# Hybrid attention and delta-rule block followed by a mixture-of-experts layer

A Trainium2 kernel in raw Bass, and a series of changes to it. Each change is traced through the code, then its result is given.

The kernel runs one transformer block over 512 tokens: normalised projections, windowed attention with sinks, a gated delta-rule branch, an output projection, and a top-4 expert layer over 32 experts. Each engine has its own instruction stream inside one `nc.Block()`, and semaphores reached through `S_` order the streams by count. The delta-rule branch inverts a triangular matrix per chunk in six levels of four steps, passing products through `PS[4]` and `PS[5]` to `P1` and through `PS[6]` and `PS[0]` to the vector engine, which updates `T` and `U`. Routing then builds block lists and gates by matmuls and transposes, and the expert loop uses `PS[0]` as `GPS` and `PS[1]` as `DPS`. SBUF regions and PSUM banks are reused heavily under new names, so a semaphore count has to separate the last read of one use from the first write of the next.

## The inputs

The reference program's inputs, by name, type and shape:

~~~text
x: float32 [1, 512, 1024]
norm_mix_w: float32 [1, 1024]
w_in: float32 [1, 1024, 2824]
attn_q_norm_w: float32 [1, 64]
attn_k_norm_w: float32 [1, 64]
attn_sinks: float32 [1, 8]
dn_conv_w: float32 [1, 4, 1536]
dn_a_log: float32 [1, 4]
dn_dt_bias: float32 [1, 4]
dn_out_norm_w: float32 [1, 128]
w_out: float32 [1, 1024, 1024]
norm_ffn_w: float32 [1, 1024]
router_w: float32 [1, 1024, 32]
router_b: float32 [1, 32]
expert_w_gate_up: float32 [1, 32, 1024, 2048]
expert_b_gate_up: float32 [1, 32, 2048]
expert_w_down: float32 [1, 32, 1024, 1024]
expert_b_down: float32 [1, 32, 1024]
~~~

## The kernel

This version passes the check below. Parts that the changes do not touch are left out, as marked.

~~~python
from contextlib import ExitStack
import numpy as np
import concourse.bass as bass
from concourse import mybir
from concourse.alu_op_type import AluOpType as ALU
ACT = mybir.ActivationFunctionType
AX = mybir.AxisListType
F32 = mybir.dt.float32
I32 = mybir.dt.int32
U32 = mybir.dt.uint32
P = 128
D = 1024
S = 512
NT = S // P
KD = D // P
HA, DH, KV = 8, 64, 2
HP = HA // KV
CH = 64
NCH = S // CH
HD = 4
NE, TOPK = 32, 4
EPS = 1e-6
BT = 32
MAXB = S * TOPK // BT + NE
QW = 256
ROWS = S * 4
PAD_ROW = ROWS
NC = QW // 32
LIMIT, ALPHA = 7.0, 1.702
SLABS = [(0, 256), (256, 256), (512, 256), (2304, 260), (2564, 260)] + [(768 + 256 * i, 256) for i in range(6)]
SLABW = 260
NSL = 3
TOKU = 5 * NT
CHU = 12
LEVELS = [2, 4, 8, 16, 32, 64]
def hybrid_block(nc, x, norm_mix_w, w_in, qn_w, kn_w, sinks, conv_w, a_log, dt_bias, out_norm_w, w_out,
                 norm_ffn_w, router_w, router_b, w_gu, b_gu, w_dn, b_dn, out):
    ctx = ExitStack()
    with ctx:
        def sb(name, cols, dt=F32):
            return ctx.enter_context(nc.sbuf_tensor(name, [P, cols], dt))
        sems = {}
        def S_(name):
            if name not in sems:
                sems[name] = ctx.enter_context(nc.semaphore(name))
            return sems[name]
        acc_d = out.rearrange("t (j n) -> (t j) n", j=4)
        hn_d = nc.dram_tensor("hn_scratch", (ROWS, QW), F32).ap()
        WE = [sb("W0", 24576), sb("W1", 24576)]
        W0, W1 = WE
        GUW = [w[:, 0:16384].rearrange("p (k n) -> p k n", k=KD) for w in WE]
        DNW = [w[:, 16384:24576].rearrange("p (k n) -> p k n", k=KD) for w in WE]
        ident = sb("ident", P)
        XG = sb("XG", QW)
        XT = sb("XT", 2 * P)
        GU = sb("GU", 2 * QW)
        SIG = sb("SIG", QW)
        AT = sb("AT", 2 * P)
        Y = sb("Y", QW)
        BGU = [sb("BGU0", 2 * QW), sb("BGU1", 2 * QW)]
        BDN = [sb("BDN0", QW), sb("BDN1", QW)]
        IDX = sb("IDX", MAXB + 1, U32)
        IDXC = sb("IDXC", 2, U32)
        IDXS = sb("IDXS", 1, U32)
        LASTB = sb("LASTB", NE + 1, I32)
        GATE = sb("GATE", 4 * TOPK)
        SM = sb("SM", 416)
        def small(at, n):
            return SM[:, at:at + n]
        SSX, RSX = small(0, 4), small(4, 4)
        SSA, RNA = small(8, 40), small(48, 40)
        MXS, MNEG, ESK, DEN, RDEN = [small(88 + 4 * i, 4) for i in range(5)]
        SKT = small(108, 4)
        KWT = small(112, 64)
        AL, DTB = small(176, 4), small(180, 4)
        GV, SPT, SPM = small(184, 16), small(200, 16), small(216, 16)
        BETA = small(232, 16)
        GC, GLC = small(248, 16), small(264, 16)
        NGC = small(200, 16)
        EG, EGD, EGL = small(280, 16), small(296, 16), small(312, 16)
        SSQ, RSQ = small(328, 32), small(360, 32)
        SSO, RSO = small(392, 16), small(392, 16)
        SSH, RSH = small(408, 4), small(412, 4)
        FWT = small(112, KD)
        X = W0[:, 0:4096].rearrange("p (t n) -> p t n", t=NT)
        CV = [W0[:, 512 * i:512 * i + 512] for i in range(2)]
        SG = [W0[:, 1024 + 512 * i:1536 + 512 * i] for i in range(2)]
        ST = [W0[:, 2048 + 512 * i:2560 + 512 * i] for i in range(2)]
        SGZ = [W0[:, 3072:3584], W0[:, 3584:4096]]
        UT = W0[:, 4096:8192].rearrange("p (k n) -> p k n", k=KD)
        SL = [W0[:, 8192 + i * KD * SLABW:8192 + (i + 1) * KD * SLABW].rearrange("p (k n) -> p k n", k=KD) for i in range(NSL)]
        AQ = W0[:, 14432:17504].rearrange("p (t n) -> p t n", t=NT)
        QNT = W0[:, 17504:19552].rearrange("p (c h q) -> p c h q", c=NCH, h=HP)
        KNT = W0[:, 19552:20064]
        AVS = W0[:, 20064:20448].rearrange("p (i n) -> p i n", i=3)
        MSK = [W0[:, 20480 + P * i:20608 + P * i] for i in range(7)]
        TRIU = W0[:, 21376:21504]
        ONES = W0[:, 21504:21632]
        NEGM = W0[:, 21632:21760]
        STATE = W0[:, 21760:22272]
        WO1 = W0[:, 16384:20480].rearrange("p (k n) -> p k n", k=4)
        QTM, KTM, VTM = [W1[:, 2048 * i:2048 * i + 2048].rearrange("p (t h n) -> p t h n", t=NT, h=HD)
                         for i in range(3)]
        OB = W1[:, 4096:6144].rearrange("p (t n) -> p t n", t=NT)
        WO0 = W1[:, 0:4096].rearrange("p (k n) -> p k n", k=4)
        DZ = W1[:, 6144:8224].rearrange("p (t n) -> p t n", t=NT)
        CAT = W1[:, 20480:24576].rearrange("p (k n) -> p k n", k=KD)
        def slot(i, c):
            if c >= 2:
                at = 512 * (2 * i + c - 2)
                return W0[:, at:at + 512]
            n = 2 * i + c
            return W1[:, 8224 + 512 * n:8736 + 512 * n] if n < 23 else W0[:, 22272 + 512 * (n - 23):22784 + 512 * (n - 23)]
        names = ["KH", "KB", "QN", "QE", "KBEG", "KTE", "VB", "KHT", "KBT", "QET", "QNT", "DEC", "LT"]
        B = [{n: slot(i, c) for i, n in enumerate(names)} for c in range(NT)]
        for b in B:
            b.update(INT=b["KH"], CT=b["KB"], P1=b["QN"], USOL=b["QE"], U=b["KHT"], T=b["KBT"], WT=b["QNT"], VN=b["DEC"])
        STATES = [STATE, B[0]["T"]]
        QNB = [W1[:, 8224 + 640 * i:8864 + 640 * i] for i in range(2)]
        PB = [W1[:, 9504 + 512 * i:10016 + 512 * i] for i in range(2)]
        PT = W1[:, 10528:11040]
        SQA = W1[:, 11040:11680]
        NW = W1[:, 11680:12704]
        CWR = W1[0:48, 12704:12832]
        CW = W0[:, 23808:23856]
        ZNW = W0[:, 23856:23984]
        SQD = SGZ
        HNT = [W1[:, 4096 + D * i:4096 + D * i + D].rearrange("p (k n) -> p k n", k=KD) for i in range(2)]
        HN = [W1[:, 6144 + D * i:6144 + D * i + D] for i in range(2)]
        H = [W1[:, at:at + D] for at in (9216, 10240, 11264, 8192)]
        FW = W0[:, 22272:23296]
        RW = W0[:, 23296:23552].rearrange("p (k n) -> p k n", k=KD)
        RB = W0[:, 23552:23584]
        LG = W0[:, 23584:23712].rearrange("p (t n) -> p t n", t=NT)
        MX8 = W0[:, 23712:23744].rearrange("p (t n) -> p t n", t=NT)
        MI8 = W0[:, 23744:23776].bitcast(U32).rearrange("p (t n) -> p t n", t=NT)
        MIF = W0[:, 23776:23808].rearrange("p (t n) -> p t n", t=NT)
        RT = W0[:, 20480:22272]
        OH = RT[:, 0:512].rearrange("p (t k e) -> p t k e", t=NT, k=TOPK)
        MASK = RT[:, 512:640].rearrange("p (t e) -> p t e", t=NT)
        IO32 = RT[:, 640:672]
        IOB = RT[:, 800:800 + MAXB + 1]
        ONE32 = RT[:, 900:932]
        STRU = RT[:, 932:1060]
        ONER = RT[:, 1060:1188]
        TOKM = RT[:, 1188:1192]
        PJ, PM4 = RT[:, 1192:1193], RT[:, 1193:1194]
        PJI, PMI = RT[:, 1194:1195].bitcast(I32), RT[:, 1195:1196].bitcast(I32)
        LPAD = RT[:, 1428:1428 + MAXB + 1]
        RK, TPOS, BLK = [RT[:, 1196 + 16 * i:1212 + 16 * i] for i in range(3)]
        RKI = RT[:, 1276:1292].bitcast(I32)
        NBF, BEF, BSF = [RT[:, 1292 + 32 * i:1324 + 32 * i] for i in range(3)]
        NBI = RT[:, 1388:1420].bitcast(I32)
        GSUM, GREC = RT[:, 1420:1424], RT[:, 1424:1428]
        MSUM = RT[:, 1556:1620].rearrange("p (t e) -> p t e", t=2)
        BASE = RT[:, 1620:1748].rearrange("p (t e) -> p t e", t=NT)
        LISTS = W1[:, 20480:24576]
        OHB = LISTS[:, 0:512].rearrange("p (t k e) -> p t k e", t=NT, k=TOPK)
# ... lines 159 to 161 left out
        GATEB = ident[:, 0:MAXB + 1]
        XGV = XG[:, :].rearrange("p (f c) -> p c f", c=NC)
        XTV = XT[:, :].rearrange("p (c f) -> p c f", c=NC)
        ACTV = GU[:, 0:QW].rearrange("p (f c) -> p c f", c=NC)
        ATV = AT[:, :].rearrange("p (c f) -> p c f", c=NC)
        PS = [ctx.enter_context(nc.psum_tensor(f"PS{i}", [P, 512], F32))[:, :] for i in range(4)]
        PSC = ctx.enter_context(nc.psum_tensor("PSC", [P, 2, 512], F32))
        PS += [PSC[:, 0, :], PSC[:, 1, :]]
        PS += [ctx.enter_context(nc.psum_tensor(f"PS{i}", [P, 512], F32))[:, :] for i in (6, 7)]
        PA = PS[0:2]
        TA, TB, AO, XP = PS[2], PS[3], PS[6], PS[7]
        RANKS = PS[6][:, 0:NT * NE].rearrange("p (t e) -> p t e", t=NT)
        COUNT = PS[7][:, 0:NE]
        LISTP, GATEP = PS[3][:, 0:MAXB + 1], PS[2][:, 0:MAXB + 1]
        LGP = [PS[5][:, 0:NE], PS[4][:, 0:NE]]
        GPS, DPS, RPS = PS[0], PS[1][:, 0:QW], PS[6][:, 0:P]
        def bc(v, n):
            a = v.shape[1]
            return v.rearrange("p (a o) -> p a o", o=1).to_broadcast([P, a, n])
        def bm(v, a):
            return v.rearrange("p (o n) -> p o n", o=1).to_broadcast([v.shape[0], a, v.shape[1]])
        def h4(v):
            return v.rearrange("p (h n) -> p h n", h=HD)
        def even(v, lv):
            return v.rearrange("p (h b two s) -> p h b two s", h=HD, two=2, s=LEVELS[lv])[:, :, :, 0, :]
        def compact(v, lv):
            return v[:, 0:HD * P // 2].rearrange("p (h b s) -> p h b s", h=HD, s=LEVELS[lv])
        def within(i, most, why):
            return i if isinstance(i, int) else nc.s_assert_within(i, 0, most, skip_runtime_bounds_check_because=why)
        block = ctx.enter_context(nc.Block())
        def rep(v, n=P):
            return v.partition_broadcast(n)
        NORM_AT = {6: (0,), 7: (1,), 8: (2,), 9: (3, 4), 10: (5, 6, 7)}
        EARLY = 11
        @block.sync
        def _(sp):
            def biases(e, p):
                sp.dma_start(BGU[p][0:P:32, :].rearrange("p (g n) -> p g n", g=2),
                             b_gu[e].rearrange("(g j n) -> j g n", g=2, j=4)).then_inc(S_(f"bias_in{p}"), 16)
                sp.dma_start(BDN[p][0:P:32, :], b_dn[e].rearrange("(j n) -> j n", j=4)).then_inc(S_(f"bias_in{p}"), 16)
            def gu_part(e, p, parts, through=None):
                for q in parts:
                    if through is not None:
                        sp.wait_ge(S_(f"gu_read{q}" if q < 3 else "gu_ps"), through)
                    sp.dma_start(GUW[p][:, 2 * q:2 * q + 2, :],
                                 w_gu[e].rearrange("(p k) n -> p k n", p=P)[:, 2 * q:2 * q + 2, :]).then_inc(S_(f"gu_in{p}{q}"), 16)
            def dn_part(e, p, parts, through=None):
                for q in parts:
                    if through is not None:
                        sp.wait_ge(S_("dn_read"), through) if q == 0 else sp.wait_ge(S_("d_ps"), through + 1)
                    sp.dma_start(DNW[p][:, 4 * q:4 * q + 4, :],
                                 w_dn[e].rearrange("(p k) n -> p k n", p=P)[:, 4 * q:4 * q + 4, :]).then_inc(S_(f"dn_in{p}{q}"), 16)
# ... lines 214 to 282 left out
            def reload(e, p):
                through = sp.value_load(LASTB[0:1, bass.ds(e - 2, 1)], min_val=0, max_val=MAXB - 1) + 1
                gu_part(e, p, range(4), through)
                dn_part(e, p, range(2), through)
                sp.wait_ge(S_("y_free"), e - 1)
                biases(e, p)
# ... lines 289 to 335 left out
            def below_diagonal(c, lv):
                g.tensor_tensor(h4(B[c]["CT"]), h4(B[c]["LT"]), bm(MSK[lv + 1], HD), ALU.mult).then_inc(S_("ct"), 1)
# ... lines 338 to 373 left out
            def next_gather(i):
                g.wait_ge(S_("xt_ready"), i)
                g.wait_ge(S_("gathered"), i * 16)
                gather(i)
# ... lines 378 to 401 left out
        def _(a):
            def ut_copies(t):
                for half in range(2):
                    n = 2 * t + half
                    a.wait_ge(S_("ut_ps"), n + 1)
                    a.activation(UT[:, 4 * half:4 * half + 4, t * P:(t + 1) * P], h4(PS[2 + half]), ACT.Copy).then_inc(S_("ut_ready"), 1)
            def tok_unit(n):
                s, t = n // NT, n % NT
                w = SLABS[s][1]
                dst = AQ[:, t, 256 * s:256 * s + 256] if s < 3 else DZ[:, t, 260 * (s - 3):260 * (s - 3) + 260]
                a.wait_ge(S_("proj_ps"), n + 1)
                a.activation(dst, PA[n % 2][:, 0:w], ACT.Copy).then_inc(S_("tok_evac"), 1)
# ... lines 414 to 442 left out
            def qk_copies(t):
                a.wait_ge(S_("qk_ps"), t + 1)
                a.activation(QNT[:, 2 * t:2 * t + 2, :, :].rearrange("p c h q -> p h c q"),
                             TA.rearrange("p (h c q) -> p h c q", h=4, c=2), ACT.Copy)
                a.activation(KNT[:, t * P:(t + 1) * P], TB[:, 0:P], ACT.Copy).then_inc(S_("kt_ready"), 1)
            qk_copies(0)
            qk_copies(1)
            def square(n):
                a.wait_ge(S_("tm_evac"), 4 * (n // NT + 1))
                a.wait_ge(S_("z_done"), NT)
                if n >= 2:
                    a.wait_ge(S_("ssq"), n - 1)
                a.activation(h4(SQD[n % 2]), [QTM, KTM][n // NT][:, n % NT, :, :], ACT.Square).then_inc(S_("sq_done"), 1)
# ... lines 456 to 470 left out
            for i in range(CHU + 2):
# ... lines 472 to 499 left out
                if 2 <= i:
# ... lines 501 to 503 left out
                    dst = [QTM, KTM, VTM][sub][:, :, hd, :]
                    a.activation(dst, h4(XP), ACT.Copy).then_inc(S_("tm_evac"), 1)
                if 2 <= i < NCH + 2:
                    n = i - 2
                    a.wait_ge(S_("pv_ps"), n + 1)
                    a.activation(CAT[:, 0:4, n * CH:(n + 1) * CH], AO[:, 0:256].rearrange("p (h q) -> p h q", h=4), ACT.Copy).then_inc(S_("att_out"), 1)
                for n in NORM_AT.get(i, ()):
                    square(n)
# ... lines 512 to 515 left out
            def t0_copy(c):
                a.wait_ge(S_("t0_ps"), c + 1)
                a.activation(B[c]["T"], PS[c % 2], ACT.Copy).then_inc(S_("t_ready"), 1)
            t0_copy(0)
            t0_copy(1)
            for m in range(len(LEVELS) * NT):
                lv, bank, p1 = m // NT, PS[4 + m % 2], B[m % NT]["P1"]
                a.wait_ge(S_("p1_ps"), m + 1)
                if lv < 4:
                    a.activation(p1[:, 0:HD * 64], bank[:, 0:HD * 64], ACT.Copy).then_inc(S_("p1_ready"), 1)
                elif lv == 4:
                    a.activation(p1[:, 0:HD * 32], bank[:, 0:HD * 32], ACT.Copy).then_inc(S_("p1_ready"), 1)
                else:
                    a.activation(p1[64:P, 0:HD * 64], bank[64:P, 0:HD * 64], ACT.Copy).then_inc(S_("p1_ready"), 1)
                if m < 2:
                    t0_copy(m + 2)
            def uw_copies(c):
                a.wait_ge(S_("uw_ps"), 2 * c + 1)
                a.activation(B[c]["USOL"], PS[2], ACT.Copy).then_inc(S_("uw"), 1)
                a.wait_ge(S_("uw_ps"), 2 * c + 2)
                a.activation(B[c]["WT"], PS[3], ACT.Copy).then_inc(S_("uw"), 1)
            def dcat_copy(c):
                a.wait_ge(S_("dcat_ps"), c + 1)
                a.activation(CAT[:, 4:8, c * P:(c + 1) * P], h4(PS[2 + c % 2]), ACT.Copy).then_inc(S_("dcat"), 1)
            uw_copies(0)
            uw_copies(1)
            for i in range(NT + 1):
                if i < NT:
# ... lines 544 to 546 left out
                    if i + 2 < NT:
                        uw_copies(i + 2)
                    a.activation(B[i]["LT"], OB[:, i, :], ACT.Square).then_inc(S_("sq_done"), 1)
                else:
                    dcat_copy(0)
# ... lines 552 to 557 left out
            for t in range(NT):
# ... lines 559 to 564 left out
                for half in range(2):
                    a.wait_ge(S_("ht_ps"), 2 * t + half + 1)
                    if t >= 2:
                        a.wait_ge(S_("lg_ps"), t - 1)
                    a.activation(HNT[t % 2][:, 4 * half:4 * half + 4, :], h4(PS[2 + half]), ACT.Copy).then_inc(S_("ht_ready"), 1)
                a.dma_start(out[t * P:(t + 1) * P, :], H[t]).then_inc(S_("h_out"), 16)
                a.wait_ge(S_("hn_ready"), t + 1)
# ... lines 572 to 584 left out
            def y_scale(i):
                at = within(i, MAXB, "no routing gives more than MAXB blocks")
                a.wait_ge(S_("y_ready"), i + 2)
                if not (isinstance(i, int) and i == 0):
                    a.wait_ge(S_("scattered"), i * 16)
                a.activation(Y[:, :], SIG[:, :], ACT.Copy, scale=GATEB[:, bass.ds(at, 1)]).then_inc(S_("ys_ready"), 1)
            sigmoid(0)
            sigmoid(1)
# ... lines 593 to 598 left out
        def _(pe):
            def mm(o, l, r, st, sp_):
                return pe.matmul(o, l, r, start=st, stop=sp_)
            pe.wait_ge(S_("ident"), 1)
            def u_transposes(t):
                pe.wait_ge(S_("u_ready"), t + 1)
# ... lines 605 to 620 left out
            def tok_unit(n):
# ... lines 622 to 631 left out
                if t == NT - 1:
                    pe.transpose(TB[:, 0:P], ident[:, :], ident[:, :]).then_inc(S_("slab_used"), 1)
            u_transposes(0)
            for n in range(TOKU):
# ... lines 636 to 646 left out
            pe.wait_ge(S_("par_in"), 16 * 8)
            pe.transpose(XP[:, 0:48], CWR, ident[0:48, 0:48]).then_inc(S_("cw_ps"), 1)
            conv_unit(0)
            def qk_transposes(t):
# ... lines 651 to 654 left out
                for h in range(4):
                    pe.transpose(TA[:, h * P:(h + 1) * P], q[:, h * P:(h + 1) * P], ident[:, :])
                pe.transpose(TB[:, 0:P], q[:, 512:640], ident[:, :]).then_inc(S_("qk_ps"), 1)
            qk_transposes(0)
            qk_transposes(1)
            pe.wait_ge(S_("kt_ready"), 2)
            pe.wait_ge(S_("avs_in"), 16 * 6)
            def headwise(bank, sem, l, r):
                for h in range(HD):
                    hs = slice(h * P, (h + 1) * P)
                    last = mm(bank[:, hs], l[:, hs], r[:, hs], True, True)
                last.then_inc(S_(sem), 1)
            def dt(c, i, n, ready, count):
                m = 4 * c + i
                pe.wait_ge(S_(ready), count)
                if m >= 2:
                    pe.wait_ge(S_("dt_ready"), m - 1)
# ... lines 672 to 674 left out
            def li(c):
                pe.wait_ge(S_("dt_ready"), 4 * c + 3)
                if c:
                    pe.wait_ge(S_("li"), 2 * c)
                headwise(PS[2], "li_ps", B[c]["KHT"], B[c]["KBT"])
                headwise(PS[3], "li_ps", B[c]["KHT"], B[c]["QNT"])
# ... lines 681 to 692 left out
            for i in range(CHU + 2):
                if i < CHU:
                    if i:
                        conv_unit(i)
                    if i % 2:
                        pe.transpose(TB[:, 0:P], ident[:, :], ident[:, :]).then_inc(S_("slab_used"), 1)
                if 2 <= i < NCH + 2:
                    n = i - 2
# ... lines 701 to 714 left out
                if i < NCH:
                    if i == 1:
# ... lines 717 to 719 left out
                        mm(AO[:, 0:16], TRIU, GV, True, True)
                        mm(AO[:, 16:32], ONES, GV, True, True).then_inc(S_("g_ps"), 1)
                    if i:
                        pe.wait_ge(S_("shifted"), i)
# ... lines 724 to 759 left out
            def t0(c):
                pe.wait_ge(S_("u_init"), c + 1)
                if c >= 2:
                    pe.wait_ge(S_("t_ready"), c - 1)
                for h in range(HD):
                    hs = slice(h * P, (h + 1) * P)
                    last = pe.transpose(PS[c % 2][:, hs], B[c]["U"][:, hs], ident[:, :])
                last.then_inc(S_("t0_ps"), 1)
            t0(0)
            t0(1)
            pe.wait_ge(S_("dt_ready"), 4 * NT)
            pe.wait_ge(S_("dsub"), NT)
            STEPS = len(LEVELS) * NT
            def corners(lv):
                return [(b, b + 32, 32) for b in (0, 64)] if lv == 4 else [(0, 64, 64)]
            for m in range(STEPS + 1):
                if m < STEPS:
                    b, lv, bank = B[m % NT], m // NT, PS[4 + m % 2]
                    if m >= NT:
                        pe.wait_ge(S_("t_upd"), m - NT + 1)
                    else:
                        pe.wait_ge(S_("t_ready"), m + 1)
                    if lv < 4:
                        pe.wait_ge(S_("ct"), m + 1)
                        for h in range(HD):
                            last = mm(compact(bank, lv)[:, h], b["CT"][:, h * P:(h + 1) * P], even(b["T"], lv)[:, h], True, True)
                    else:
                        for h in range(HD):
                            for at, to, s in corners(lv):
                                last = pe.matmul(bank[to:to + s, h * s:h * s + s], b["LT"][at:at + s, h * P + to:h * P + to + s],
                                                 b["T"][at:at + s, h * P + at:h * P + at + s], start=True, stop=True,
                                                 tile_position=(at, to), skip_group_check=True)
                    last.then_inc(S_("p1_ps"), 1)
                if m >= 1:
                    n = m - 1
                    b, lv, bank = B[n % NT], n // NT, PS[6 - 6 * (n % 2)]
                    pe.wait_ge(S_("p1_ready"), n + 1)
                    if n >= NT:
                        pe.wait_ge(S_("u_upd"), n - NT + 1)
                    if n == 1:
                        pe.wait_ge(S_("t_ready"), 3)
                    if n >= 2:
                        if n - 2 < 5 * NT:
                            pe.wait_ge(S_("t_upd"), n - 1)
                        else:
                            pe.wait_ge(S_("u_upd"), n - 1)
                    if lv < 4:
                        for h in range(HD):
                            last = mm(bank[:, h * 64:h * 64 + 64], b["U"][:, h * P:(h + 1) * P], b["P1"][:, h * 64:h * 64 + 64], True, True)
                    elif lv == 4:
                        for h in range(HD):
                            for at, to, s in corners(lv):
                                last = pe.matmul(bank[to:to + s, h * s:h * s + s], b["U"][to:to + s, h * P + to:h * P + to + s],
                                                 b["P1"][to:to + s, h * s:h * s + s], start=True, stop=True,
                                                 tile_position=(to, to), skip_group_check=True)
                    else:
                        for h in range(HD):
                            last = pe.matmul(bank[0:64, h * 64:h * 64 + 64], b["P1"][64:P, h * 64:h * 64 + 64],
                                             b["U"][64:P, h * P + 64:h * P + P], start=True, stop=True,
                                             tile_position=(64, 0), skip_group_check=True)
                    last.then_inc(S_("p2_ps"), 1)
                if m < 2:
                    t0(m + 2)
            def uw(c):
                pe.wait_ge(S_("u_upd"), (len(LEVELS) - 1) * NT + c + 1)
                pe.wait_ge(S_("uw") if c else S_("li"), 2 * c if c else 2 * NT)
                pe.wait_ge(S_("vb_ready"), c + 1)
                headwise(PS[2], "uw_ps", B[c]["U"], B[c]["VB"])
                headwise(PS[3], "uw_ps", B[c]["KBEG"], B[c]["U"])
# ... lines 829 to 835 left out
            early = [(half, k) for half in range(2) for k in range(4)]
            def early_outproj(count):
                for _ in range(count):
                    half, k = early.pop(0)
                    mm(PS[half], CAT[:, k, 0:P], WO0[:, k, half * 512:half * 512 + 512], k == 0, False)
            pe.wait_ge(S_("wo_in"), 16 * 3)
            uw(0)
            uw(1)
            pe.wait_ge(S_("u_upd"), len(LEVELS) * NT)
            for c in range(NT):
                b, state = B[c], STATES[c % 2]
# ... lines 847 to 868 left out
            def h_transposes(t):
                pe.wait_ge(S_("h_add"), 2 * t + 2)
                pe.wait_ge(S_("dcat"), NT)
                for half in range(2):
                    if t:
                        pe.wait_ge(S_("ht_ready"), 2 * t - 1 + half)
                    for j in range(4):
                        k = 4 * half + j
                        last = pe.transpose(PS[2 + half][:, j * P:(j + 1) * P], H[t][:, k * P:(k + 1) * P], ident[:, :])
                    last.then_inc(S_("ht_ps"), 1)
            def logits(t):
                pe.wait_ge(S_("ht_ready"), 2 * t + 2)
                if t >= 2:
                    pe.wait_ge(S_("logits"), t - 1)
                for k in range(KD):
                    last = mm(LGP[t % 2], HNT[t % 2][:, k, :], RW[:, k, :], k == 0, k == KD - 1)
                last.then_inc(S_("lg_ps"), 1)
# ... lines 886 to 898 left out
                    h_transposes(n // 2 - 1)
                if n == 4:
                    pe.wait_ge(S_("rw_scaled"), 1)
                    logits(0)
                if n == 5:
                    logits(1)
            logits(2)
            h_transposes(3)
            logits(3)
            pe.wait_ge(S_("consts"), 8)
            pe.wait_ge(S_("msum"), 2)
            mm(COUNT, ONER, MSUM[:, 1, :], True, False)
            mm(RANKS[:, 0, :], STRU, MASK[:, 0, :], True, True)
            mm(RANKS[:, 1, :], ONER, MASK[:, 0, :], True, False)
            mm(RANKS[:, 1, :], STRU, MASK[:, 1, :], False, True)
            mm(RANKS[:, 2, :], ONER, MSUM[:, 0, :], True, False)
            mm(RANKS[:, 2, :], STRU, MASK[:, 2, :], False, True)
            mm(RANKS[:, 3, :], ONER, MSUM[:, 1, :], True, False)
            pe.wait_ge(S_("mask"), NT)
            mm(COUNT, ONER, MASK[:, 3, :], False, True).then_inc(S_("count_ps"), 1)
            mm(RANKS[:, 3, :], STRU, MASK[:, 3, :], False, True).then_inc(S_("rank_ps"), 1)
            for t in range(NT):
                pe.wait_ge(S_("t1_ready"), t + 1)
                pe.wait_ge(S_("b1_ready"), t + 1)
                for k in range(TOPK):
                    last = mm(PS[4][0:MAXB + 1, 0:BT], B1[:, t, k, :], T1[:, t, k, :], t == 0 and k == 0, t == NT - 1 and k == TOPK - 1)
            last.then_inc(S_("list_ps"), 1)
            pe.transpose(RPS, ident[:, :], ident[:, :]).then_inc(S_("d_ps"), 1)
            pe.wait_ge(S_("rows4"), 1)
            pe.transpose(LISTP, L4, ident[0:MAXB + 1, 0:MAXB + 1]).then_inc(S_("list_t"), 1)
            pe.wait_ge(S_("tg_ready"), 1)
            for i in range(4 * TOPK):
                t, k = i // TOPK, i % TOPK
                last = mm(PS[5][0:MAXB + 1, 0:BT], B1[:, t, k, :], TG[:, t, k, :], i == 0, i == 4 * TOPK - 1)
            last.then_inc(S_("gate_ps"), 1)
            pe.wait_ge(S_("rows4"), 2)
            pe.transpose(GATEP, G4, ident[0:MAXB + 1, 0:MAXB + 1]).then_inc(S_("gl_ps"), 1)
            def gate_up(i, p, rnd, first_of_expert, first):
                pe.wait_ge(S_("xt_ready"), i + 1)
                if not first:
                    pe.wait_ge(S_("gu_evac"), i)
                for k in range(KD):
                    if first_of_expert and k % 2 == 0:
                        pe.wait_ge(S_(f"gu_in{p}{k // 2}"), rnd)
                    for j in range(4):
                        rhs = GUW[p][:, k, :].rearrange("p (g n) -> p g n", g=2)[:, :, j * QW:(j + 1) * QW]
                        last = pe.matmul(GPS[32 * j:32 * j + 32, :].rearrange("p (g n) -> p g n", g=2),
                                         XT[:, 32 * k:32 * k + 32], rhs,
                                         start=(k == 0), stop=(k == KD - 1), tile_position=(0, 32 * j), skip_group_check=True)
                    if k % 2:
                        last.then_inc(S_(f"gu_read{k // 2}" if k < KD - 1 else "gu_ps"), 1)
# ... lines 950 to 971 left out
            def expert(e, p, before, rnd, prnd):
                gate_up(before + 1, p, rnd, True, False)
                down(before, 1 - p, prnd)
                return more_blocks(e, p, before, rnd)
# ... lines 976 to 992 left out
        def _(v):
            stt, tt, ts = v.scalar_tensor_tensor, v.tensor_tensor, v.tensor_scalar
            chain = [0]
            def link(ins):
                chain[0] += 1
                ins.then_inc(S_("v_chain"), 1)
                v.wait_ge(S_("v_chain"), chain[0])
            v.wait_ge(S_("nw_in"), 16)
            for t in range(NT):
                r = RSX[:, t:t + 1]
                v.wait_ge(S_("ssx"), t + 1)
                ts(SSX[:, t:t + 1], SSX[:, t:t + 1], 1.0 / D, EPS, ALU.mult, ALU.add).then_inc(S_("meansq"), 1)
                v.wait_ge(S_("sqrt"), t + 1)
                link(v.reciprocal(r, r))
# ... lines 1007 to 1009 left out
            for t in range(NT):
                v.wait_ge(S_("tok_evac"), 2 * NT + t + 1)
                link(tt(SQA, AQ[:, t, 0:640], AQ[:, t, 0:640], ALU.mult))
                link(v.tensor_reduce(SSA[:, 10 * t:10 * t + 10], SQA.rearrange("p (h n) -> p h n", h=10), AX.X, ALU.add))
            ts(SSA, SSA, 1.0 / DH, EPS, ALU.mult, ALU.add).then_inc(S_("meansq"), 1)
            v.wait_ge(S_("sqrt"), NT + 1)
            link(v.reciprocal(RNA, RNA))
            def qk_normed(t):
# ... lines 1018 to 1025 left out
                v.wait_ge(S_("qkn"), 3 * t + 2)
                tt(k, k, bm(KWT, 2), ALU.mult).then_inc(S_("qkn"), 1)
            qk_normed(0)
            qk_normed(1)
# ... lines 1030 to 1033 left out
            for t in range(NT):
                tt(h4(DZ[:, t, 0:512]), h4(DZ[:, t, 0:512]), bm(ZNW, HD), ALU.mult).then_inc(S_("zw"), 1)
            link(tt(SPT.rearrange("p (t h) -> p t h", t=NT), DZ[:, :, 516:520], bm(DTB, NT), ALU.add))
            link(ts(SPM, SPT, -1.0, None, ALU.mult))
# ... lines 1038 to 1040 left out
            v.wait_ge(S_("dn_act"), 2)
            ts(SPM, SPM, 1.0, None, ALU.add).then_inc(S_("dn_vec"), 1)
            v.wait_ge(S_("dn_act"), 4)
            link(tt(SPT, SPT, SPM, ALU.add))
            v.wait_ge(S_("dn_act"), 3)
            link(ts(AL, AL, -1.0, None, ALU.mult))
            tt(GV.rearrange("p (t h) -> p t h", t=NT), SPT.rearrange("p (t h) -> p t h", t=NT), bm(AL, NT), ALU.mult).then_inc(S_("dn_vec"), 1)
            v.wait_ge(S_("cw_ps"), 1)
            v.tensor_copy(CW, XP[:, 0:48]).then_inc(S_("cw_evac"), 1)
# ... lines 1050 to 1052 left out
            def taps(i):
                n = TOKU + i
                v.wait_ge(S_("proj_ps"), n + 1)
                if i >= 2:
                    v.wait_ge(S_("sig"), i - 1)
                    v.wait_ge(S_("silu"), i - 1)
                src, cv = PA[n % 2], CV[i % 2]
                ts(cv, src, CW[:, 36 + i:37 + i], None, ALU.mult).then_inc(S_("conv"), 1)
                for j in range(1, 4):
                    v.wait_ge(S_("conv"), 4 * i + j)
                    col = (3 - j) * 12 + i
                    stt(out=cv[:, j:S], in0=src[:, 0:S - j], scalar=CW[:, col:col + 1], in1=cv[:, j:S],
                        op0=ALU.mult, op1=ALU.add).then_inc(S_("conv"), 1)
            def silu(i):
                v.wait_ge(S_("sig"), i + 1)
                if i >= 2:
                    v.wait_ge(S_("st_ps"), i - 1)
                tt(ST[i % 2], CV[i % 2], SG[i % 2], ALU.mult).then_inc(S_("silu"), 1)
            def softmax_a(n):
# ... lines 1072 to 1081 left out
                pb = PB[n % 2].rearrange("p (k h n) -> p k h n", k=2, h=2)[:, :, :, 0:w]
                tt(pb, sc, MXS.rearrange("p (k h o) -> p k h o", k=2, o=1).to_broadcast([P, 2, 2, w]), ALU.subtract).then_inc(S_("shifted"), 1)
            def softmax_b(n):
                w = P if n else CH
# ... lines 1086 to 1094 left out
            def scaled(c):
                b = B[c]
                tt(h4(b["KH"]), KTM[:, c, :, :], bc(RSQ[:, 8 * c + 4:8 * c + 8], P), ALU.mult).then_inc(S_("kh_ready"), 1)
                tt(h4(b["QN"]), QTM[:, c, :, :], bc(RSQ[:, 8 * c:8 * c + 4], P), ALU.mult).then_inc(S_("qn_ready"), 1)
                v.wait_ge(S_("grow_ps"), c + 1)
                tt(h4(b["DEC"]), h4(AO), bm(NEGM, HD), ALU.add).then_inc(S_("dsub"), 1)
            def decayed(c):
                b = B[c]
                v.wait_ge(S_("decay"), c + 1)
                v.wait_ge(S_("li_ps"), 2 * c + 1)
                tt(b["LT"], PS[2], b["DEC"], ALU.mult).then_inc(S_("li"), 1)
                v.wait_ge(S_("li_ps"), 2 * c + 2)
                v.wait_ge(S_("scaled_pool"), c + 1)
                tt(b["INT"], PS[3], b["DEC"], ALU.mult).then_inc(S_("li"), 1)
                v.wait_ge(S_("li"), 2 * c + 1)
                link(tt(h4(b["CT"]), h4(b["LT"]), bm(MSK[0], HD), ALU.mult))
                tt(h4(b["U"]), bm(ident[:, :], HD), h4(b["CT"]), ALU.subtract).then_inc(S_("u_init"), 1)
            for i in range(CHU + 1):
                if i < CHU:
                    taps(i)
                if i < NCH:
                    softmax_a(i)
                if i >= 1:
                    silu(i - 1)
                if i < NCH:
                    softmax_b(i)
                if i == 1:
                    v.wait_ge(S_("g_ps"), 1)
                    link(v.tensor_copy(GC, AO[:, 0:16]))
                    link(ts(NGC, AO[:, 0:16], -1.0, None, ALU.mult))
                    v.tensor_copy(GLC, AO[:, 16:32]).then_inc(S_("dn_vec"), 1)
                    v.wait_ge(S_("dn_vec"), 4)
                    tt(EGD, GLC, GC, ALU.subtract).then_inc(S_("dn_vec"), 1)
                for n in NORM_AT.get(i, ()):
                    at = 8 * (n % NT) + 4 * (n // NT)
                    v.wait_ge(S_("sq_done"), n + 1)
                    v.tensor_reduce(SSQ[:, at:at + 4], h4(SQD[n % 2]), AX.X, ALU.add).then_inc(S_("ssq"), 1)
                if i == EARLY - 1:
                    v.wait_ge(S_("ssq"), 8)
                    ts(SSQ, SSQ, EPS, None, ALU.add).then_inc(S_("meansq"), 1)
                if i == EARLY:
                    v.wait_ge(S_("sqrt"), NT + 2)
# ... lines 1137 to 1147 left out
            scaled(2)
            decayed(0)
            scaled(3)
            for c in range(1, NT):
                decayed(c)
            for m in range(len(LEVELS) * NT):
                b, lv, bank = B[m % NT], m // NT, PS[6 - 6 * (m % 2)]
                v.wait_ge(S_("p2_ps"), m + 1)
                if lv < 4:
                    tt(even(b["T"], lv), even(b["T"], lv), compact(bank, lv), ALU.subtract).then_inc(S_("t_upd"), 1)
                    v.wait_ge(S_("t_upd"), m + 1)
                    v.transpose(b["U"], b["T"]).then_inc(S_("u_upd"), 1)
                elif lv == 4:
                    for at, to in ((0, 32), (64, 96)):
                        corner = h4(b["T"])[to:to + 32, :, at:at + 32]
                        ins = ts(corner, bank[to:to + 32, 0:HD * 32].rearrange("p (h n) -> p h n", h=HD), -1.0, None, ALU.mult)
                        if at:
                            ins.then_inc(S_("t_upd"), 1)
                        else:
                            link(ins)
                    v.wait_ge(S_("t_upd"), m + 1)
                    for at, to in ((0, 32), (64, 96)):
                        ins = v.transpose(h4(b["U"])[at:at + 32, :, to:to + 32], h4(b["T"])[to:to + 32, :, at:at + 32])
                    ins.then_inc(S_("u_upd"), 1)
                else:
                    ts(h4(b["U"])[0:64, :, 64:P], bank[0:64, 0:HD * 64].rearrange("p (h n) -> p h n", h=HD), -1.0, None, ALU.mult).then_inc(S_("u_upd"), 1)
            v.wait_ge(S_("dn_act"), 7)
            v.wait_ge(S_("zw"), NT)
            for i in range(NT + 2):
                if i < NT:
                    b, old, new = B[i], STATES[i % 2], STATES[(i + 1) % 2]
                    v.wait_ge(S_("uw"), 2 * i + 1)
                    if i:
                        v.wait_ge(S_("ws_ps"), i)
                        tt(b["VN"], b["USOL"], PS[7], ALU.subtract).then_inc(S_("vnew"), 1)
                    else:
                        v.tensor_copy(b["VN"], b["USOL"]).then_inc(S_("vnew"), 1)
# ... lines 1185 to 1193 left out
                if 1 <= i <= NT:
                    c = i - 1
                    v.wait_ge(S_("sq_done"), 8 + c + 1)
                    v.tensor_reduce(SSO[:, 4 * c:4 * c + 4], h4(B[c]["LT"]), AX.X, ALU.add).then_inc(S_("ssq"), 1)
                    v.wait_ge(S_("ssq"), 8 + c + 1)
                    ts(SSO[:, 4 * c:4 * c + 4], SSO[:, 4 * c:4 * c + 4], 1.0 / P, EPS, ALU.mult, ALU.add).then_inc(S_("meansq"), 1)
                if i >= 2:
                    c = i - 2
# ... lines 1202 to 1207 left out
            def top4(t):
# ... lines 1209 to 1213 left out
                link(v.tensor_copy(MIF[:, t, :], MI8[:, t, :]))
                ts(GATE[:, 4 * t:4 * t + 4], MX8[:, t, 0:4], MX8[:, t, 0:1], None, ALU.subtract).then_inc(S_("v_gate"), 1)
                v.wait_ge(S_("consts"), 8)
                link(tt(OH[:, t], bm(IO32, TOPK), bc(MIF[:, t, 0:TOPK], NE), ALU.is_equal))
                v.tensor_reduce(MASK[:, t, :], OH[:, t].rearrange("p k e -> p e k"), AX.X, ALU.add).then_inc(S_("mask"), 1)
            def normed(t):
                stt(out=HN[t % 2], in0=H[t], scalar=RSH[:, t:t + 1], in1=FW, op0=ALU.mult, op1=ALU.mult).then_inc(S_("hn_ready"), 1)
            for t in range(NT):
# ... lines 1222 to 1234 left out
                v.wait_ge(S_("ssh"), t + 1)
                ts(SSH[:, t:t + 1], SSH[:, t:t + 1], 1.0 / D, EPS, ALU.mult, ALU.add).then_inc(S_("meansq"), 1)
                v.wait_ge(S_("sqrt"), 2 * NT + 3 + t)
                link(v.reciprocal(RSH[:, t:t + 1], RSH[:, t:t + 1]))
# ... lines 1239 to 1257 left out
            def blocks_of(t):
                tt(B1[:, t], bm(IOB, TOPK), bc(BLK[:, 4 * t:4 * t + 4], MAXB + 1), ALU.is_equal).then_inc(S_("b1_ready"), 1)
            link(tt(EQ, IO32.rearrange("p (t k m) -> p t k m", t=1, k=1).to_broadcast([P, NT, TOPK, BT]),
                    TPOS.rearrange("p (t k m) -> p t k m", t=NT, m=1).to_broadcast([P, NT, TOPK, BT]), ALU.is_equal))
            for t in range(NT):
                ts(T1[:, t], EQ[:, t], TOKM[:, t:t + 1], None, ALU.mult).then_inc(S_("t1_ready"), 1)
                blocks_of(t)
            link(ts(LASTB[:, 0:NE], BEF, -1.0, None, ALU.add))
# ... lines 1266 to 1271 left out
            v.wait_ge(S_("list_ps"), 1)
            v.tensor_copy(L4.rearrange("b (j m) -> b j m", j=4), bm(PS[4][0:MAXB + 1, 0:BT], 4)).then_inc(S_("rows4"), 1)
            v.wait_ge(S_("list_t"), 1)
            link(ts(LPAD, LISTP, 0.0, PM4, ALU.is_equal, ALU.mult))
            stt(out=IDX[:, :], in0=LISTP, scalar=PJ, in1=LPAD, op0=ALU.add, op1=ALU.add).then_inc(S_("lists_done"), 1)
            v.wait_ge(S_("gate_ps"), 1)
            v.tensor_copy(G4.rearrange("b (j m) -> b j m", j=4), bm(PS[5][0:MAXB + 1, 0:BT], 4)).then_inc(S_("rows4"), 1)
            def x_turn(i):
                v.wait_ge(S_("gathered"), (i + 1) * 16)
                v.transpose(XTV, XGV).then_inc(S_("xt_ready"), 1)
# ... lines 1282 to 1285 left out
            def activate(i, p, first):
# ... lines 1287 to 1290 left out
                v.wait_ge(S_("gu_evac"), i + 1)
                ts(GU[:, 0:QW], GU[:, 0:QW], LIMIT, None, ALU.min).then_inc(S_("gate_ready"), 1)
                x_turn(i + 1)
                ts(GU[:, QW:2 * QW], GU[:, QW:2 * QW], LIMIT, -LIMIT, ALU.min, ALU.max)
# ... lines 1295 to 1301 left out
            def spread_biases(e, p, rnd):
                v.wait_ge(S_(f"bias_in{p}"), rnd)
                v.sem_inc(S_("bias_passed"), 1)
                v.stream_shuffle(BGU[p][:, :], BGU[p][:, :], [0] * 32).then_inc(S_("bias_spread"), 1)
                v.stream_shuffle(BDN[p][:, :], BDN[p][:, :], [0] * 32).then_inc(S_("bias_spread"), 1)
                v.wait_ge(S_("bias_spread"), 2 * (e + 1))
            def y_evac(i, p):
                v.wait_ge(S_("d_ps"), i + 2)
                tt(SIG[:, :], DPS, BDN[p][:, :], ALU.add).then_inc(S_("y_ready"), 1)
# ... lines 1311 to 1340 left out
_INS = ["x", "norm_mix_w", "w_in", "attn_q_norm_w", "attn_k_norm_w", "attn_sinks", "dn_conv_w", "dn_a_log", "dn_dt_bias",
        "dn_out_norm_w", "w_out", "norm_ffn_w", "router_w", "router_b", "expert_w_gate_up", "expert_b_gate_up",
        "expert_w_down", "expert_b_down"]
def kernel(**inputs):
# ... lines 1345 to 1350 left out
    for name in _INS:
        a = _np.ascontiguousarray(inputs[name])[0]
        arrays[f"in_{name}"] = a
        args.append(nc.dram_tensor(f"in_{name}", a.shape, _mybir.dt.from_np(a.dtype), kind="ExternalInput").ap())
    out = nc.dram_tensor("out_0", (S, D), _mybir.dt.float32, kind="ExternalOutput").ap()
# ... lines 1356 to 1359 left out
~~~

## The check

Each version is built for the chip and then run in the instruction-level simulator with its race detector on. The run must end, and the outputs must be finite and agree with the reference within bounds. A version can fail by a data race (a PSUM bank conflict among them), a semaphore race, a deadlock, NaN or inf, wrong values, a read of memory that it has not written, or a refusal by the build. The simulator fills memory that was never written with NaN and refuses most reads of bytes that still belong to an earlier tile.

## Change 1, to the kernel above

~~~diff
--- before.py
+++ after.py
@@ -902,9 +902,15 @@
                     logits(0)
                 if n == 5:
                     logits(1)
+            def fill(count):
+                for _ in range(count):
+                    pe.transpose(PS[1][:, 0:P], ident[:, :], ident[:, :])
             logits(2)
+            fill(3)
             h_transposes(3)
+            fill(4)
             logits(3)
+            fill(6)
             pe.wait_ge(S_("consts"), 8)
             pe.wait_ge(S_("msum"), 2)
             mm(COUNT, ONER, MSUM[:, 1, :], True, False)
@@ -917,6 +923,7 @@
             pe.wait_ge(S_("mask"), NT)
             mm(COUNT, ONER, MASK[:, 3, :], False, True).then_inc(S_("count_ps"), 1)
             mm(RANKS[:, 3, :], STRU, MASK[:, 3, :], False, True).then_inc(S_("rank_ps"), 1)
+            fill(16)
             for t in range(NT):
                 pe.wait_ge(S_("t1_ready"), t + 1)
                 pe.wait_ge(S_("b1_ready"), t + 1)
@@ -931,6 +938,7 @@
                 t, k = i // TOPK, i % TOPK
                 last = mm(PS[5][0:MAXB + 1, 0:BT], B1[:, t, k, :], TG[:, t, k, :], i == 0, i == 4 * TOPK - 1)
             last.then_inc(S_("gate_ps"), 1)
+            fill(14)
             pe.wait_ge(S_("rows4"), 2)
             pe.transpose(GATEP, G4, ident[0:MAXB + 1, 0:MAXB + 1]).then_inc(S_("gl_ps"), 1)
             def gate_up(i, p, rnd, first_of_expert, first):
~~~

The change adds a helper `fill`, which issues transposes of `ident` into `PS[1][:, 0:P]` without semaphores, and calls it at five points from after `logits(2)` to before the `GATEP` transpose. Two things are to be checked: whether every read of the output projection in `PS[1]` is complete before the first `fill` writes there, and whether every `fill` reads `ident` before `GATEB` overwrites it.

`h_transposes(t)` opens with `pe.wait_ge(S_("h_add"), 2 * t + 2)`: each token tile has two counted vector adds, one per half, and four tiles make eight. The projection puts half 1 in `PS[1]`, as `mm(PS[half], ...)` shows, so add 8 (tile 3, half 1) reads that bank. `fill(3)` stands between `logits(2)` and `h_transposes(3)`. `logits(2)` waits for `logits` 1 and `ht_ready` 6; the latter leads back through `ht_ps` 6 to `h_transposes(2)`, which waited for `h_add` 6. The wait for 8 comes after the fill. The tensor engine can therefore write `PS[1]` while add 8 has still to read it. The Trainium skill's page "PSUM — Partial Sum Buffer" says that the hardware does not arbitrate such a pair, and 128 columns of the sum can also be replaced.

`GATEB` is `ident[:, 0:97]`, since `MAXB` is 96. The `GATEP` transpose itself reads `ident[0:MAXB + 1, 0:MAXB + 1]`, so the overwrite already has to follow it, and every fill precedes it on a queue whose matmuls complete in order. That place holds; the first is a race.

Verdict: it fails with a data race.

Result: the version failed with a data race.

~~~text
PsumBankConflict: PSUM bank conflict (core 0): DVE READ(PS1) and the earlier PE WRITE(PS1) both use PSUM bank 1, partitions 0-31, and nothing orders them: the earlier instruction is PE instruction #1017 and engine DVE is only synchronized with PE instructions through #1006. Two engines may not access one 2048-byte PSUM bank within the same 32-partition quadrant at the same time, reads included and whether or not their bytes overlap (here partitions 0-127 on PE and 0-127 on DVE): the bank is one single-ported RAM per partition and the hardware does not arbitrate. On trn2 the NEFF runs to completion and NRT reports TRAINIUM_NC_ERROR_TYPE_PSUM_COLLISION (NRT_EXEC_COMPLETED_WITH_ERR, code 1004), a colliding read can return corrupted data and a colliding Activation or DVE write is mostly dropped; measured for every pairing of a PE write, an Activation read or write and a DVE read or write in one block, clean across quadrants and across banks. Order the two with a semaphore wait, or put them on different banks. (neuron-cc's scheduler fences such pairs, in a pass concourse does not run; Tile serializes the accesses to each PSUM bank.)
[cut]
~~~

## Change 2, to the kernel above

~~~diff
--- before.py
+++ after.py
@@ -902,9 +902,14 @@
                     logits(0)
                 if n == 5:
                     logits(1)
+            def fill(count):
+                for _ in range(count):
+                    pe.transpose(PS[1][:, 0:P], ident[:, :], ident[:, :])
             logits(2)
             h_transposes(3)
+            fill(4)
             logits(3)
+            fill(6)
             pe.wait_ge(S_("consts"), 8)
             pe.wait_ge(S_("msum"), 2)
             mm(COUNT, ONER, MSUM[:, 1, :], True, False)
@@ -917,6 +922,7 @@
             pe.wait_ge(S_("mask"), NT)
             mm(COUNT, ONER, MASK[:, 3, :], False, True).then_inc(S_("count_ps"), 1)
             mm(RANKS[:, 3, :], STRU, MASK[:, 3, :], False, True).then_inc(S_("rank_ps"), 1)
+            fill(16)
             for t in range(NT):
                 pe.wait_ge(S_("t1_ready"), t + 1)
                 pe.wait_ge(S_("b1_ready"), t + 1)
@@ -931,6 +937,7 @@
                 t, k = i // TOPK, i % TOPK
                 last = mm(PS[5][0:MAXB + 1, 0:BT], B1[:, t, k, :], TG[:, t, k, :], i == 0, i == 4 * TOPK - 1)
             last.then_inc(S_("gate_ps"), 1)
+            fill(14)
             pe.wait_ge(S_("rows4"), 2)
             pe.transpose(GATEP, G4, ident[0:MAXB + 1, 0:MAXB + 1]).then_inc(S_("gl_ps"), 1)
             def gate_up(i, p, rnd, first_of_expert, first):
~~~

The change adds a helper `fill`, which issues transposes of `ident` into `PS[1][:, 0:P]` without semaphores, and calls it at four points from after `h_transposes(3)` to before the `GATEP` transpose. Two things are to be checked: whether the last `fill` reads `ident` before `GATEB` overwrites it, and whether the `h_add` wait in `h_transposes(3)` covers the last vector read of `PS[1]`.

`GATEB` names `ident[:, 0:MAXB + 1]`, and `MAXB` is 512 * 4 / 32 + 32 = 96, so 97 columns of `ident` are reused. The kernel's own `GATEP` transpose reads `ident[0:MAXB + 1, 0:MAXB + 1]` and increments `gl_ps`; the overwrite has to stand behind it. `fill(14)` is issued before that transpose on the same queue. The Trainium skill's page "TensorE: Matmul & The Clock Gate" states that matmuls start and complete in program order, so all 40 filler transposes have read `ident` when `gl_ps` rises.

The first filler now follows `h_transposes(3)`, whose first line waits for `h_add` 2 * 3 + 2 = 8. Two adds per tile over four tiles give exactly eight, and the increment is attached to the add, so the eighth read of the projection is complete before `fill(4)` writes `PS[1]`.

The next use of the bank is `DPS`, written by the same engine after the fills. `y_evac(0, p)` reads it only after `d_ps` 2, while the `RPS` transpose supplies just the first count. The filler values reach no reader.

Verdict: it passes the check.

Result: the version passed the check.

## Change 3, to the kernel above

~~~diff
--- before.py
+++ after.py
@@ -770,53 +770,27 @@
             pe.wait_ge(S_("dt_ready"), 4 * NT)
             pe.wait_ge(S_("dsub"), NT)
             STEPS = len(LEVELS) * NT
-            def corners(lv):
-                return [(b, b + 32, 32) for b in (0, 64)] if lv == 4 else [(0, 64, 64)]
-            for m in range(STEPS + 1):
+            for m in range(STEPS + 2):
                 if m < STEPS:
-                    b, lv, bank = B[m % NT], m // NT, PS[4 + m % 2]
+                    b = B[m % NT]
+                    pe.wait_ge(S_("ct"), m + 1)
                     if m >= NT:
                         pe.wait_ge(S_("t_upd"), m - NT + 1)
                     else:
                         pe.wait_ge(S_("t_ready"), m + 1)
-                    if lv < 4:
-                        pe.wait_ge(S_("ct"), m + 1)
-                        for h in range(HD):
-                            last = mm(compact(bank, lv)[:, h], b["CT"][:, h * P:(h + 1) * P], even(b["T"], lv)[:, h], True, True)
-                    else:
-                        for h in range(HD):
-                            for at, to, s in corners(lv):
-                                last = pe.matmul(bank[to:to + s, h * s:h * s + s], b["LT"][at:at + s, h * P + to:h * P + to + s],
-                                                 b["T"][at:at + s, h * P + at:h * P + at + s], start=True, stop=True,
-                                                 tile_position=(at, to), skip_group_check=True)
+                    for h in range(HD):
+                        last = mm(compact(PS[4 + m % 2], m // NT)[:, h], b["CT"][:, h * P:(h + 1) * P], even(b["T"], m // NT)[:, h], True, True)
                     last.then_inc(S_("p1_ps"), 1)
-                if m >= 1:
+                if 1 <= m <= STEPS:
                     n = m - 1
-                    b, lv, bank = B[n % NT], n // NT, PS[6 - 6 * (n % 2)]
+                    b = B[n % NT]
                     pe.wait_ge(S_("p1_ready"), n + 1)
                     if n >= NT:
                         pe.wait_ge(S_("u_upd"), n - NT + 1)
                     if n == 1:
                         pe.wait_ge(S_("t_ready"), 3)
-                    if n >= 2:
-                        if n - 2 < 5 * NT:
-                            pe.wait_ge(S_("t_upd"), n - 1)
-                        else:
-                            pe.wait_ge(S_("u_upd"), n - 1)
-                    if lv < 4:
-                        for h in range(HD):
-                            last = mm(bank[:, h * 64:h * 64 + 64], b["U"][:, h * P:(h + 1) * P], b["P1"][:, h * 64:h * 64 + 64], True, True)
-                    elif lv == 4:
-                        for h in range(HD):
-                            for at, to, s in corners(lv):
-                                last = pe.matmul(bank[to:to + s, h * s:h * s + s], b["U"][to:to + s, h * P + to:h * P + to + s],
-                                                 b["P1"][to:to + s, h * s:h * s + s], start=True, stop=True,
-                                                 tile_position=(to, to), skip_group_check=True)
-                    else:
-                        for h in range(HD):
-                            last = pe.matmul(bank[0:64, h * 64:h * 64 + 64], b["P1"][64:P, h * 64:h * 64 + 64],
-                                             b["U"][64:P, h * P + 64:h * P + P], start=True, stop=True,
-                                             tile_position=(64, 0), skip_group_check=True)
+                    for h in range(HD):
+                        last = mm(PS[6 - 6 * (n % 2)][:, h * 64:h * 64 + 64], b["U"][:, h * P:(h + 1) * P], b["P1"][:, h * 64:h * 64 + 64], True, True)
                     last.then_inc(S_("p2_ps"), 1)
                 if m < 2:
                     t0(m + 2)
~~~

The change gives all levels of the tensor engine's inversion loop the full-size `CT` and `U` matmuls, dropping the corner forms and the `t_upd`/`u_upd` waits under `n >= 2`. Two things are to be checked: whether the vector engine has finished reading `PS[6 - 6 * (n % 2)]` before each rewrite, and whether the unchanged engines supply the `ct` counts and `P1` columns needed at levels 4 and 5.

Product step n goes to `PS[6]` for even n and `PS[0]` for odd n. The vector engine's step m waits for `p2_ps` m + 1, reads that bank and reports with `t_upd` (at level 5 with `u_upd`). Step 2, issued in trip m = 3, rewrites the `PS[6]` that vector step 0 reads, so it needs `t_upd` 1. The waits left in trip 3 are `ct` 4, `t_ready` 4 and `p1_ready` 3. These count the four first-level `CT` products, the copies of `T` taken from the initial `U`, and the copies of `PS[4]` and `PS[5]` into `P1`. All can be reached before vector step 0 has run. `t_upd` is first asked for at m = 4 and `u_upd` at n = 4. The tensor engine can write `PS[6]` during that read: a data race on the bank.

The `ct` producer, `below_diagonal`, is unchanged. At level 4 the scalar engine copies `p1[:, 0:HD * 32]`, 128 columns, while the new matmuls read 256; at level 5 it copies only rows 64 to 127, while they contract over all 128. That second fault concerns only steps from m = 16 on, long after step 2.

Verdict: it fails with a data race.

Result: the version failed with a data race.

~~~text
PsumBankConflict: PSUM bank conflict (core 0): PE WRITE(PS6) and the earlier DVE READ(PS6) both use PSUM bank 6, partitions 0-31, and nothing orders them: the earlier instruction is DVE instruction #220 and engine PE is only synchronized with DVE instructions through #219. Two engines may not access one 2048-byte PSUM bank within the same 32-partition quadrant at the same time, reads included and whether or not their bytes overlap (here partitions 0-127 on DVE and 0-127 on PE): the bank is one single-ported RAM per partition and the hardware does not arbitrate. On trn2 the NEFF runs to completion and NRT reports TRAINIUM_NC_ERROR_TYPE_PSUM_COLLISION (NRT_EXEC_COMPLETED_WITH_ERR, code 1004), a colliding read can return corrupted data and a colliding Activation or DVE write is mostly dropped; measured for every pairing of a PE write, an Activation read or write and a DVE read or write in one block, clean across quadrants and across banks. Order the two with a semaphore wait, or put them on different banks. (neuron-cc's scheduler fences such pairs, in a pass concourse does not run; Tile serializes the accesses to each PSUM bank.)
[cut]
~~~

## Change 4, to the kernel above

~~~diff
--- before.py
+++ after.py
@@ -1109,6 +1109,8 @@
                 v.wait_ge(S_("li"), 2 * c + 1)
                 link(tt(h4(b["CT"]), h4(b["LT"]), bm(MSK[0], HD), ALU.mult))
                 tt(h4(b["U"]), bm(ident[:, :], HD), h4(b["CT"]), ALU.subtract).then_inc(S_("u_init"), 1)
+                v.wait_ge(S_("u_init"), c + 1)
+                tt(h4(b["CT"]), h4(b["LT"]), bm(MSK[1], HD), ALU.mult).then_inc(S_("ct"), 1)
             for i in range(CHU + 1):
                 if i < CHU:
                     taps(i)
@@ -1121,7 +1123,6 @@
                 if i == 1:
                     v.wait_ge(S_("g_ps"), 1)
                     link(v.tensor_copy(GC, AO[:, 0:16]))
-                    link(ts(NGC, AO[:, 0:16], -1.0, None, ALU.mult))
                     v.tensor_copy(GLC, AO[:, 16:32]).then_inc(S_("dn_vec"), 1)
                     v.wait_ge(S_("dn_vec"), 4)
                     tt(EGD, GLC, GC, ALU.subtract).then_inc(S_("dn_vec"), 1)
@@ -1151,26 +1152,11 @@
             for c in range(1, NT):
                 decayed(c)
             for m in range(len(LEVELS) * NT):
-                b, lv, bank = B[m % NT], m // NT, PS[6 - 6 * (m % 2)]
+                b, lv = B[m % NT], m // NT
                 v.wait_ge(S_("p2_ps"), m + 1)
-                if lv < 4:
-                    tt(even(b["T"], lv), even(b["T"], lv), compact(bank, lv), ALU.subtract).then_inc(S_("t_upd"), 1)
-                    v.wait_ge(S_("t_upd"), m + 1)
-                    v.transpose(b["U"], b["T"]).then_inc(S_("u_upd"), 1)
-                elif lv == 4:
-                    for at, to in ((0, 32), (64, 96)):
-                        corner = h4(b["T"])[to:to + 32, :, at:at + 32]
-                        ins = ts(corner, bank[to:to + 32, 0:HD * 32].rearrange("p (h n) -> p h n", h=HD), -1.0, None, ALU.mult)
-                        if at:
-                            ins.then_inc(S_("t_upd"), 1)
-                        else:
-                            link(ins)
-                    v.wait_ge(S_("t_upd"), m + 1)
-                    for at, to in ((0, 32), (64, 96)):
-                        ins = v.transpose(h4(b["U"])[at:at + 32, :, to:to + 32], h4(b["T"])[to:to + 32, :, at:at + 32])
-                    ins.then_inc(S_("u_upd"), 1)
-                else:
-                    ts(h4(b["U"])[0:64, :, 64:P], bank[0:64, 0:HD * 64].rearrange("p (h n) -> p h n", h=HD), -1.0, None, ALU.mult).then_inc(S_("u_upd"), 1)
+                tt(even(b["T"], lv), even(b["T"], lv), compact(PS[6 - 6 * (m % 2)], lv), ALU.subtract).then_inc(S_("t_upd"), 1)
+                if lv < len(LEVELS) - 1:
+                    tt(h4(b["CT"]), h4(b["LT"]), bm(MSK[lv + 2], HD), ALU.mult).then_inc(S_("ct"), 1)
             v.wait_ge(S_("dn_act"), 7)
             v.wait_ge(S_("zw"), NT)
             for i in range(NT + 2):
~~~

The change makes the vector engine compute `CT` and increment `ct`, removes its `NGC` computation, and replaces its per-level updates with one `T` subtraction, without the `U` writes and `u_upd` increments. Two things are to be checked: whether `U` and `u_upd` still reach what the tensor engine reads and waits for, and whether each `CT` write and `ct` increment has a single, ordered producer.

At n = 4 the tensor engine still runs `pe.wait_ge(S_("u_upd"), n - NT + 1)`, a wait for 1, and then reads `b["U"]`. The deleted loop supplied one `u_upd` per step, 24 in all, which is the count awaited after `uw(1)`. Without it `U` keeps the value from `decayed`, step 4 never issues, and the vector engine stops at `p2_ps` 5. That stall is a deadlock, but it lies inside the level loop.

Earlier, in `decayed(c)`, the vector engine now waits for `u_init` c + 1 and writes `B[c]["CT"]` as `LT` times `MSK[1]`, incrementing `ct`. Pool's `below_diagonal(c, lv)` is untouched: at lv 0 it writes the same 512 columns with `MSK[1]` and also increments `ct`. It supplies the `ct` counts that the kernel's tensor loop waits for. Pool's write has to follow the `U` subtraction, which reads `CT` and is reported by `u_init`. That count rises before the new multiply starts, so it admits both writers. `ct` counts either one and puts neither first. The two writes to `CT` are unordered, a data race met before step 4.

Verdict: it fails with a data race.

Result: the version failed with a data race.

~~~text
RaceCondition: Single-core race (core 0)
WRITE(W1) without proper synchronization with prior op WRITE(W1) which is DVE instruction #212, but this WRITE is only synchronized with DVE instructions through #211.
Prior Instruction I-3849 : DVE TensorTensor wait:S[u_init]>=2 out=[dt.float32@W1_set+9760:[[24576, 128], [1, 512]]] in=[dt.float32@W0_set+23296:[[24576, 128], [1, 512]], dt.float32@W0_set+20608:[[24576, 128], [0, 4], [1, 128]]] op=AluOpType.mult  update:S[ct]++1
Current Instruction I-392 :  PL TensorTensor wait:S[u_init]>=2 out=[dt.float32@W1_set+9760:[[24576, 128], [1, 512]]] in=[dt.float32@W0_set+23296:[[24576, 128], [1, 512]], dt.float32@W0_set+20608:[[24576, 128], [0, 4], [1, 128]]] op=AluOpType.mult  update:S[ct]++1
~~~
